# A change to a kernel

A Trainium2 kernel in raw Bass. Each change is traced through the code before it is run; then its result is given, and at the end why.

## The inputs

From the reference program:

~~~python
D_MODEL = 2048
BATCH = 1
SEQ = 256
DEPTH = 1
DEC_BATCH = 8
DEC_SEQ = 8
PAST_LEN = 2048
PAGE_SIZE = 128
NORM_EPS = 1e-6
RWKV_HEAD_DIM = 64
RWKV_WIDTH = D_MODEL // 2
RWKV_HEADS = RWKV_WIDTH // RWKV_HEAD_DIM
W_LORA = 96
A_LORA = 96
G_LORA = 256
RWKV_PROJ = 3 * RWKV_WIDTH + W_LORA + A_LORA + G_LORA
RWKV_GN_EPS = 64e-5
V_DIM = 128
MLA_WIDTH = D_MODEL - RWKV_WIDTH
MLA_HEADS = MLA_WIDTH // V_DIM
Q_LORA = 512
KV_LORA = 256
NOPE_DIM = 128
ROPE_DIM = 64
ROPE_THETA = 10000.0
MLA_SCALE = (NOPE_DIM + ROPE_DIM) ** -0.5
Q_BLOCK = 128
IN_PROJ = RWKV_PROJ + Q_LORA + KV_LORA + ROPE_DIM
MIX_WIDTH = RWKV_WIDTH + MLA_WIDTH
MEM_TOKENS = 256
MEM_HEADS = 4
MEM_HEAD_DIM = 128
MEM_WIDTH = MEM_HEADS * MEM_HEAD_DIM
MEM_SCALE = MEM_HEAD_DIM ** -0.5
N_GROUPS = 4
EXPERTS_PER_GROUP = 8
N_EXPERTS = N_GROUPS * EXPERTS_PER_GROUP
TOP_K = 2
EXPERT_FF = 512
MOE_BLOCK = 128
kernel_name = "hymba_rwkv7_mla_hmoe_step"
F32 = jnp.float32
~~~

The reference program's inputs, by name, type and shape:

~~~text
x_prompt: float32 [1, 256, 2048]
x_sample: float32 [8, 8, 2048]
mem_prompt: float32 [1, 256, 2048]
cache_kv_latent: float32 [1, 160, 128, 256]
cache_k_rope: float32 [1, 160, 128, 64]
cache_mem_k: float32 [1, 8, 256, 4, 128]
cache_mem_v: float32 [1, 8, 256, 4, 128]
state_rwkv: float32 [1, 8, 16, 64, 64]
state_rwkv_shift: float32 [1, 8, 3520]
page_table: int32 [8, 16]
ln_mix_g: float32 [1, 2048]
w_in: float32 [1, 2048, 4352]
rwkv_mu: float32 [1, 3520]
rwkv_w0: float32 [1, 1024]
rwkv_w_w2: float32 [1, 96, 1024]
rwkv_a0: float32 [1, 1024]
rwkv_w_a2: float32 [1, 96, 1024]
rwkv_w_g2: float32 [1, 256, 1024]
rwkv_k_k: float32 [1, 1024]
rwkv_k_a: float32 [1, 1024]
rwkv_r_k: float32 [1, 16, 64]
rwkv_gn_g: float32 [1, 1024]
rwkv_gn_b: float32 [1, 1024]
mla_q_norm_g: float32 [1, 512]
mla_w_qb: float32 [1, 512, 1536]
mla_kv_norm_g: float32 [1, 256]
mla_w_kvb: float32 [1, 256, 2048]
w_out: float32 [1, 2048, 2048]
ln_mem_g: float32 [1, 2048]
mem_norm_g: float32 [1, 2048]
w_mq: float32 [1, 2048, 512]
w_mk: float32 [1, 2048, 512]
w_mv: float32 [1, 2048, 512]
w_mo: float32 [1, 512, 2048]
ln_moe_g: float32 [1, 2048]
w_router_c: float32 [1, 2048, 4]
b_router_c: float32 [1, 4]
w_router_f: float32 [1, 2048, 32]
b_router_f: float32 [1, 32]
w_gate: float32 [1, 32, 2048, 512]
w_up: float32 [1, 32, 2048, 512]
w_down: float32 [1, 32, 512, 2048]
final_norm_g: float32 [2048]
~~~

## The kernel

This version passes the check below. Parts that the changes do not touch are left out, as marked.

~~~python
import math
from contextlib import ExitStack
import concourse.bass as bass
import numpy as np
from concourse import mybir
F32 = mybir.dt.float32
I32 = mybir.dt.int32
ALU = mybir.AluOpType
ACT = mybir.ActivationFunctionType
AX = mybir.AxisListType
D = 2048
DT = D // 128
SEQ, NB, ND = 256, 8, 8
TILE = (128, 128, NB * ND)
T = sum(TILE)
# ... lines 16 to 23 left out
MEM, MEMH = 256, 4
# ... lines 25 to 31 left out
CH = 32
SUB = 16
NCH = SEQ // CH
HP = 8
HD = 64
# ... lines 37 to 47 left out
TABLE_AT = {}
# ... lines 49 to 92 left out
class Shared:
    def __init__(self):
        self.finished = []
    def semaphore(self, nc, name):
        self.finished.append(nc.alloc_semaphore(name))
# ... lines 98 to 105 left out
    def vec(self, name):
        at, n = VECTOR_AT[name]
        return self.vectors[:, at:at + n]
    def table(self, name):
        at, n = TABLE_AT[name]
        return self.tables_sb[:, at:at + n]
def load_front(nc, d, S):
    with ExitStack() as ctx:
# ... lines 114 to 119 left out
        cleared = sem("cleared"); rows_in = sem("vec_in"); x_in = [sem(f"x_in{i}") for i in range(3)]; prev_in = sem("prev_in"); tables_in = sem("tables_in"); ident_in = sem("ident_in")
# ... lines 121 to 128 left out
        squares = [S.xh[:, :, :].rearrange("p t n -> p (t n)")[:, D * e:D * e + D] for e in (0, 1, 0)]
        with nc.Block() as block:
# ... lines 131 to 222 left out
            def _(dve):
                def scale(i):
                    n = TILE[i]
                    dve.wait_ge(rooted, i + 1)
                    dve.reciprocal(inv[0:n, i:i + 1], root[0:n, i:i + 1]).then_inc(inverted, 1)
                    dve.wait_ge(inverted, i + 1)
                    dve.wait_ge(raw_turned, 4 * i + 4)
                    dve.tensor_scalar(x[0:n, i, :], x[0:n, i, :], inv[0:n, i:i + 1], None, ALU.mult).then_inc(scaled, 1)
# ... lines 231 to 265 left out
def project_in(nc, d, S, outs):
    total = len(IN_TILES)
    MIXED = [s for s, (t, _, _) in enumerate(IN_TILES) if t < 28]
    with ExitStack() as ctx:
# ... lines 270 to 278 left out
        PAIR = 3 * T + E_W
        part = lambda i, n: lora[:, 2 * PAIR + T * i:2 * PAIR + T * i + n]
        cum, einv, bb = ([lora[:, PAIR * e + T * i:PAIR * e + T * i + T] for e in range(2)] for i in range(3))
# ... lines 282 to 289 left out
        high, low, done = sem("high"), sem("low"), sem("done"); parked = sem("xT_parked"); lora_in = sem("lora_in")
# ... lines 291 to 301 left out
        with nc.Block() as block:
# ... lines 303 to 386 left out
            def _(act):
# ... lines 388 to 420 left out
                for s, (t, c, m) in enumerate(IN_TILES):
# ... lines 422 to 434 left out
                    if s == 4:
# ... lines 436 to 438 left out
                        act.activation(S.sg[:, :, :], xw[:, 2:4, :], ACT.Sigmoid).then_inc(squashed, 1)
                    for n in Z_AT.get(s, ()):
# ... lines 441 to 444 left out
                        act.activation(o[:, n % 8, :], p_z[n % 2][:, 0:T], ACT.Sigmoid, bias=b[:, n % 8:n % 8 + 1]).then_inc(z_used, 1)
# ... lines 446 to 454 left out
            def _(dve):
# ... lines 456 to 462 left out
                def step(ins):
                    done_[0] += 1
                    ins.then_inc(chain, 1)
                    dve.wait_ge(chain, done_[0])
                def front(j):
# ... lines 468 to 472 left out
                    dve.tensor_tensor_scan(cum[e], S.table("carry"), S.lw[:, j, :], 0.0, ALU.mult, ALU.add).then_inc(cum_made, 1)
# ... lines 474 to 479 left out
                def finish_front(j):
# ... lines 481 to 489 left out
                    dve.scalar_tensor_tensor(S.a[:, j, :], bb[e], -1.0, S.a[:, j, :], ALU.mult, ALU.mult).then_inc(b_made, 1)
# ... lines 491 to 505 left out
                for s, (t, c, m) in enumerate(IN_TILES):
# ... lines 507 to 516 left out
                        dve.scalar_tensor_tensor(own[:, :, 0], S.prev[0:m, t, :], mu[0:m, t:t + 1], own[:, :, 0], ALU.mult, ALU.add).then_inc(mixed, 1)
                    elif t % 2:
                        dve.wait_ge(done, s + 1)
                        dve.wait_ge(other, t - 28)
                        dve.tensor_copy(dst[t], bank[0:m, 0:T]).then_inc(other, 1)
                    if s in starts:
                        front(starts[s])
# ... lines 524 to 529 stand in the diff
        uses += [(("D", q, h), "A") for h in range(2)]
    uses += [("DS", "V"), (("PT", 0), "A"), (("PT", 1), "A"), ("PTS", "A")]
    products = [((m, q), "V") for q in range(2) for m in ("Rk", "Rb", "Ak")] + [((m, "S"), "V") for m in ("Rk", "Rb", "Ak")]
    turns = [((f, n), "A") for f in ("v", "al") for n in range(5)]
    while products or turns:
        if products:
            (m, q), e = products.pop(0)
            uses += [((m, q), e)] if q == "S" else [((m, q, h), e) for h in range(2)]
        if turns:
            uses.append(turns.pop(0))
    uses += [((f, n), "A") for f in ("be", "ke") for n in range(5)]
    uses += [(("X0", p), "A") for p in range(5)]
    uses += [(("PB", 0), "V"), (("PB", 1), "V"), ("PBS", "V")]
    uses += [(("Y", j), "VA"[j % 2]) for j in range(HP)] + [(("YS", u), "VA"[u]) for u in range(2)]
    for q in range(2):
        uses += [(("Rh", q, x), "V") for x in range(2)] + [(("Yl", q, x), "A") for x in range(2)]
# ... lines 546 to 564 stand in the diff
        sem = lambda n: S.semaphore(nc, n)
        ident = S.ident
        X_W, SOLVE_W, TMP_W = 5120, HP * 576, 3840
        names = [("cum", FULL), ("epos", HP * 336), ("bb", FULL), ("tmp", TMP_W), ("einv", FULL), ("X", X_W), ("solve", SOLVE_W), ("st_in", 2048)]
        at = {n: sum(w for _, w in names[:i]) for i, (n, _) in enumerate(names)}
        S.arena = sb("rw_arena", [128, sum(w for _, w in names)])
        S.at_X, S.at_solve = at["X"], at["solve"]
        eall = S.eall
        def flat(n, off, w):
            return S.arena[:, at[n] + off:at[n] + off + w]
# ... lines 575 to 577 left out
        rho, be, ka, al, bend = r, a, S.kp, S.al, lw
# ... lines 579 to 585 left out
        tok = {"v": flat("einv", 0, FULL), "be": S.kp[:, :, :].rearrange("p j t -> p (j t)"), "ke": aflat}
        rows = {n: x[:, 0:2048].rearrange("p (m n) -> p m n", n=128) for n, x in tok.items()}
        rowsS = {n: x[:, 2048:2560].rearrange("p (j n) -> p j n", j=HP) for n, x in tok.items()}
        b_exp = vflat[:, 0:HP * 288].rearrange("p (j b n) -> p j b n", j=HP, b=4); k_exp = lwflat[:, 0:HP * 288].rearrange("p (j b n) -> p j b n", j=HP, b=4)
        Dl = flat("solve", 0, 1024).rearrange("p (t s) -> p t s", t=CH); Tm = flat("solve", 1024, 1024).rearrange("p (c s) -> p c s", c=CH); prod = flat("solve", 2048, 1024).rearrange("p (c s) -> p c s", c=CH)
        DlS = flat("solve", 3072, 256).rearrange("p (b t s) -> p b t s", b=4, t=8); TmS = flat("solve", 3328, 256).rearrange("p (b c s) -> p b c s", b=4, c=8)
        DSm = flat("solve", 3584, 256).rearrange("p (j s b) -> p j s b", j=HP, s=8); DSc = flat("solve", 3840, 256).rearrange("p (s m) -> p s m", s=8)
        mts = flat("solve", 0, HP * 576).rearrange("p (j b n) -> p j b n", j=HP, b=NB)
        S.mt = S.arena[:, at["cum"]:at["cum"] + 4096].rearrange("p (j c n) -> p j c n", j=HP, c=NCH)
        S.nn = S.arena[:, at["bb"]:at["bb"] + 4096].rearrange("p (c j n) -> p c j n", c=NCH, j=HP)
        assert at["epos"] == at["cum"] + FULL and HP * 336 >= 2560 and at["tmp"] == at["bb"] + FULL
        S.y = y = S.al
# ... lines 598 to 604 stand in the diff
        USES = head_uses()
        AT = {n: i for i, (n, _) in enumerate(USES)}
        count = lambda e, i: sum(e in x for _, x in USES[:i + 1])
        B = lambda n: bank[AT[n] % 8]
        filled = sem("rw_filled"); emptied = {"V": sem("rw_emptied_v"), "A": sem("rw_emptied_a")}
        names = ["bend_made", "kend_made", "cleared", "DS_summed", "multiplied", "solved", "b_exp_made", "k_exp_made", "mt_eye", "mts_eye", "g2_in", "biased", "g_maxed", "g_inverted", "scaled", "fin_out"]
        (bend_made, kend_made, cleared, DS_summed, multiplied, solved, b_exp_made, k_exp_made, mt_eye, mts_eye, g2_in, biased, g_maxed, g_inverted, scaled, fin_out) = (sem("rw_" + n) for n in names)
        st_loaded = [sem(f"rw_st_loaded{p}") for p in range(4)]
        st_stored = [sem("rw_st_stored_even"), sem("rw_st_stored_odd")]
# ... lines 614 to 622 stand in the diff
                for e in USES[i][1]:
                    pe.wait_ge(emptied[e], count(e, i))
        full_of = lambda eng, n: eng.wait_ge(filled, AT[n] + 1)
        empty_of = lambda eng, e, n: eng.wait_ge(emptied[e], count(e, AT[n]))
        with nc.Block() as block:
            @block.sync
            def _(sp):
                def load(p):
                    for jj in range(2):
                        for h in range(2):
                            sp.dma_start(st_in[p][64 * jj:64 * jj + 64, :, 64 * h:64 * h + 64], state[:, 4 * p + 2 * jj + h, :, :].rearrange("b v k -> v b k")).then_inc(st_loaded[p], 16)
                load(0)
                load(1)
                sp.wait_ge(filled, AT[("Y", 0)] + 1)
                load(2)
                sp.wait_ge(filled, AT[("Yl", 1, 1)] + 1)
                sp.wait_ge(k_exp_made, 2)
                load(3)
                sp.wait_ge(filled, AT[("N", 1, 3)] + 1)
                sp.dma_start(w_g2, d['rwkv_w_g2'][0].rearrange("(t p) n -> p t n", p=128)).then_inc(g2_in, 16)
                for j in range(HP):
                    sp.wait_ge(emptied["A"], count("A", AT[("st", j, 1)]))
# ... lines 645 to 647 left out
                sp.dma_start(outs[6][0, 0].rearrange("h v k -> v h k"), fin.rearrange("v (h k) -> v h k", h=16)).then_inc(fin_out, 16)
# ... lines 649 to 652 left out
            def _(pool):
                pool.memset(DSc, 0.0).then_inc(cleared, 1)
                pool.memset(Tm, 0.0).then_inc(cleared, 1)
                pool.memset(TmS, 0.0).then_inc(cleared, 1)
                pool.wait_ge(cleared, 3)
                pool.memset(Tm.rearrange("p c s -> p (c s)")[:, 0:CH * CH:CH + 1], 1.0).then_inc(cleared, 1)
                pool.memset(TmS.rearrange("p b c s -> p b (c s)")[:, :, 0:64:9], 1.0).then_inc(cleared, 1)
                pool.memset(gn_eps[:, :], GN_EPS).then_inc(cleared, 1)
                own = S.table("own4").unsqueeze(1).unsqueeze(3).to_broadcast([128, HP, 4, 64])
                empty_of(pool, "A", ("be", 4))
                pool.tensor_tensor(b_exp[:, :, :, 0:64], rowsS["be"].unsqueeze(2).to_broadcast([128, HP, 4, 64]), own, ALU.mult).then_inc(b_exp_made, 1)
                empty_of(pool, "A", ("ke", 4))
                pool.tensor_tensor(k_exp[:, :, :, 0:64], rowsS["ke"].unsqueeze(2).to_broadcast([128, HP, 4, 64]), own, ALU.mult).then_inc(k_exp_made, 1)
                empty_of(pool, "V", ("Rk", "S"))
                pool.tensor_copy(k_exp[:, :, :, 64:72], RkS_at.rearrange("p j (b t) -> p j b t", b=4)).then_inc(k_exp_made, 1)
                eye = S.table("eye2").unsqueeze(1).unsqueeze(1)
                pool.wait_ge(filled, AT["PBS"] + 1)
                for u in range(2):
                    js = slice(4 * u, 4 * u + 4)
                    pool.tensor_tensor(mts[:, js, :, 0:64], eye.to_broadcast([128, 4, NB, 64]), eall[:, js, 1, :].unsqueeze(3).to_broadcast([128, 4, NB, 64]), ALU.mult).then_inc(mts_eye, 1)
                pool.wait_ge(filled, AT[("Rh", 0, 0)])
                for u in range(2):
                    js = slice(4 * u, 4 * u + 4)
                    pool.tensor_tensor(S.mt[:, js, :, :], eye.to_broadcast([128, 4, NCH, 64]), eall[:, js, 0, :].unsqueeze(3).to_broadcast([128, 4, NCH, 64]), ALU.mult).then_inc(mt_eye, 1)
                for u in range(2):
                    js = slice(4 * u, 4 * u + 4)
                    pool.tensor_copy(mts[:, js, :, 64:72], rho[:, js, SEQ:T].rearrange("p j (b t) -> p j b t", b=NB)).then_inc(mts_eye, 1)
            @block.tensor
            def _(pe):
                def both(m, q, lhs, rhs):
                    for h in range(2):
                        free(pe, (m, q, h))
                    for jj in range(4):
                        j = 4 * q + jj
                        for i in range(2):
                            for x, h in ((0, 0), (1, 1), (1, 0), (0, 1)):
                                hk, t = slice(64 * h, 64 * h + 64), slice(128 * i + 64 * x, 128 * i + 64 * x + 64)
                                ins = pe.matmul(B((m, q, h))[64 * x:64 * x + 64, 128 * jj + 64 * i:128 * jj + 64 * i + 64], lhs[hk, j, t], rhs[hk, j, t], start=True, stop=True)
                                if jj == 3 and i == 1 and (x, h) in ((1, 0), (0, 1)):
                                    ins.then_inc(filled, 1)
                def sample(n, lhs, rhs):
                    free(pe, n)
                    for j in range(HP):
                        for x in range(2):
                            for h in range(2):
                                hk, t = slice(64 * h, 64 * h + 64), slice(SEQ + 32 * x, SEQ + 32 * x + 32)
                                ins = pe.matmul(B(n)[64 * h + 32 * x:64 * h + 32 * x + 32, 32 * j:32 * j + 32], lhs[hk, j, t], rhs[hk, j, t], start=True, stop=True)
                    ins.then_inc(filled, 1)
                def turn(f, n, x):
# ... lines 702 to 705 left out
                    else:
                        for j in range(HP):
                            for h in range(2):
                                hk = slice(64 * h, 64 * h + 64)
# ... lines 710 to 714 left out
                for u in range(2):
                    free(pe, ("PT", u))
                    empty_of(pe, "A", ("D", 1, 1))
                    for s in range(16 * u, 16 * u + 16):
                        for g in range(4):
                            gg = slice(32 * g, 32 * g + 32)
# ... lines 721 to 724 left out
                for s in range(8):
                    for g in range(4):
                        gg = slice(32 * g, 32 * g + 32)
# ... lines 728 to 746 left out
                for p in range(4):
# ... lines 748 to 756 left out
                    ins.then_inc(filled, 1)
                free(pe, ("X0", 4))
                for j in range(HP):
                    for g in range(4):
                        gg = slice(32 * g, 32 * g + 32)
                        ins = pe.matmul(B(("X0", 4))[gg, 64 * j:64 * j + 64], AkS[gg, j, :], rowsS["v"][gg, j, :], start=True, stop=True)
                ins.then_inc(filled, 1)
                pe.wait_ge(solved, CH - 1)
                for u in range(2):
                    free(pe, ("PB", u))
                    for t in range(16 * u, 16 * u + 16):
                        for g in range(4):
                            gg = slice(32 * g, 32 * g + 32)
                            ins = pe.matmul(B(("PB", u))[gg, 32 * (t % 16):32 * (t % 16) + 32], Tm[gg, :, t], ident[gg, gg], start=True, stop=True)
                    ins.then_inc(filled, 1)
                free(pe, "PBS")
                for t in range(8):
                    for g in range(4):
                        gg = slice(32 * g, 32 * g + 32)
                        ins = pe.matmul(B("PBS")[gg, 8 * t:8 * t + 8], TmS[gg, :, :, t].rearrange("p b c -> p (b c)"), ident[gg, 32 * g:32 * g + 8], start=True, stop=True)
                ins.then_inc(filled, 1)
                empty_of(pe, "V", "PBS")
                empty_of(pe, "A", ("X0", 4))
                for j in range(HP):
# ... lines 781 to 787 left out
                    ins.then_inc(filled, 1)
                for u in range(2):
                    free(pe, ("YS", u))
                    for jj in range(4):
                        for g in range(4):
                            gg = slice(32 * g, 32 * g + 32)
                            ins = pe.matmul(B(("YS", u))[gg, 128 * jj:128 * jj + 128], TTS[gg, 4 * u + jj, :], XS[gg, 4 * u + jj, :], start=True, stop=True)
                    ins.then_inc(filled, 1)
                def responses(n, q, terms):
                    for x in range(2):
                        free(pe, (n, q, x))
                    for jj in range(4):
                        for i in range(2):
                            m = 2 * (4 * q + jj) + i
                            o = 128 * jj + 64 * i
                            for z, (lhs, rhs) in enumerate(terms):
                                for x, h in ((1, 1), (0, 0), (0, 1), (1, 0)):
                                    hk, xx = slice(64 * h, 64 * h + 64), slice(64 * x, 64 * x + 64)
                                    ins = pe.matmul(B((n, q, x))[hk, o:o + 64], lhs(xx, m, h), rhs[xx, h, m, :], start=(z == 0), stop=(z == len(terms) - 1))
                                    if (jj, i, z) == (3, 1, len(terms) - 1) and x != h:
                                        ins.then_inc(filled, 1)
                def maps_of(n, q, terms):
                    for g in range(4):
                        free(pe, (n, q, g))
                    for jj in range(4):
                        for i in range(2):
                            m = 2 * (4 * q + jj) + i
                            o = 128 * jj + 64 * i
                            for z, (lhs, rhs) in enumerate(terms):
                                for h in range(2):
                                    hk = slice(64 * h, 64 * h + 64)
                                    for g in range(4):
                                        gg = slice(32 * g, 32 * g + 32)
                                        ins = pe.matmul(B((n, q, g))[hk, o:o + 64], lhs(gg, m, h), rhs(gg, m, h), start=(z == 0), stop=(z == len(terms) - 1))
                                        if (jj, i, z, h) == (3, 1, len(terms) - 1, 1):
                                            ins.then_inc(filled, 1)
# ... lines 824 to 831 left out
                for q in range(2):
                    maps_of("M", q, [(Ya, row("be"))])
                    maps_of("N", q, [(row("be"), Yv), (row("ke"), row("v"))])
                def maps(j):
                    free(pe, ("sig", j))
                    pe.wait_ge(st_loaded[j // 2], 64)
                    jj = slice(64 * (j % 2), 64 * (j % 2) + 64)
                    for b in range(NB):
                        ins = pe.transpose(B(("sig", j))[:, 64 * b:64 * b + 64], st_in[j // 2][jj, b, :], ident[jj, jj])
# ... lines 841 to 846 stand in the diff
                        ins.then_inc(filled, 1)
                def states(j):
# ... lines 849 to 864 stand in the diff
                pe.wait_ge(b_exp_made, 1)
                pe.wait_ge(k_exp_made, 2)
                def chain(c):
                    free(pe, ("ch", c))
                    empty_of(pe, "V", ("ch", c - 1) if c >= 2 else ("M", 1, 3))
                    if c == 1:
                        empty_of(pe, "A", ("N", 1, 3))
                    for j in range(HP):
                        for h in range(2):
                            hk = slice(64 * h, 64 * h + 64)
                            ins = pe.matmul(B(("ch", c))[hk, 64 * j:64 * j + 64], S.mt[hk, j, c, :], S.nn[hk, c - 1, j, :], start=True, stop=True)
                    ins.then_inc(filled, 1)
                def outputs(c):
                    free(pe, ("yp", c))
                    for j in range(HP):
                        for h in range(2):
                            hk = slice(64 * h, 64 * h + 64)
                            ins = pe.matmul(B(("yp", c))[hk, CH * j:CH * j + CH], S.nn[hk, c - 1, j, :], rho[hk, j, CH * c:CH * c + CH], start=True, stop=True)
# ... lines 883 to 935 stand in the diff
                for q in range(2):
                    for h in range(2):
                        full_of(act, ("D", q, h))
                        done(act.copy(D_[:, h, 8 * q:8 * q + 8, :].rearrange("p m n -> p (m n)"), B(("D", q, h))[:, :]))
                for u in range(2):
                    full_of(act, ("PT", u))
# ... lines 942 to 973 left out
                        done(ins)
                def state(j):
                    if j >= 2:
                        act.wait_ge(st_stored[j % 2], 32 * (j // 2))
                    for n in range(2):
                        full_of(act, ("st", j, n))
# ... lines 980 to 1009 stand in the diff
                def front_ends(q):
                    e = eall[:, 4 * q:4 * q + 4, :, :]
                    for dst, src, made in ((bend, be, bend_made), (kend, ka, kend_made)):
                        dve.tensor_tensor(pv(dst, q), pv(src, q), e[:, :, 0, :].unsqueeze(3).to_broadcast([128, 4, NCH, CH]), ALU.mult)
                        dve.tensor_tensor(sv(dst, q), sv(src, q), e[:, :, 1, :].unsqueeze(3).to_broadcast([128, 4, NB, ND]), ALU.mult).then_inc(made, 1)
                dve.wait_ge(cleared, 6)
# ... lines 1016 to 1037 left out
                def solve(t, dst, coefficients, known, tmp):
                    k_[0] += 1
                    dve.tensor_tensor(tmp, known, coefficients, ALU.mult).then_inc(multiplied, 1)
# ... lines 1041 to 1043 left out
                for t in range(1, 8):
                    solve(t, TmS[:, :, 0:t, t], DlS[:, :, t, 0:t].unsqueeze(2).to_broadcast([128, 4, t, t]), TmS[:, :, 0:t, 0:t], small[:, :, 0:t, 0:t]).then_inc(DS_summed, 1)
                    dve.wait_ge(DS_summed, t + 1)
                for t in range(1, CH):
                    solve(t, Tm[:, 0:t, t], Dl[:, t, 0:t].unsqueeze(1).to_broadcast([128, t, t]), Tm[:, 0:t, 0:t], prod[:, 0:t, 0:t]).then_inc(solved, 1)
# ... lines 1049 to 1073 left out
                        done(ins)
                for q in range(2):
                    dve.wait_ge(mt_eye, q + 1)
                    for g in range(4):
                        full_of(dve, ("M", q, g))
                        for i in range(2):
# ... lines 1080 to 1123 stand in the diff
        ps = lambda n, s=(128, 512): ctx.enter_context(nc.psum_tensor(n, list(s), F32))
        sem = lambda n: S.semaphore(nc, n)
        w_qb = S.w_qb
        w_ukT = sb("w_ukT", [128, MH, KVL]); w_rope = sb("w_rope", [128, MH // 2, 4, 2 * ROPE]); paired = sem("rope_weights_paired")
        q_nope = sb("q_nope", [128, MH, T]); q_raw = sb("q_raw", [128, MH // 2, T])
        turned_q = sb("turned_q", [128, 2, T]); plain_q = sb("plain_q", [128, 2, T]); turned_k = sb("turned_k", [64, T]); sin_k = sb("sin_k", [64, T])
        sums = sb("feature_sums", [128, 2, T]); root = sb("feature_root", [128, 2, T]); inv = sb("feature_inv", [128, 2, T]); cos_q = sb("cos_q", [128, T]); sin_q = sb("sin_q", [128, T])
        squares = S.q_lat[:, 0, 0:6, :]
        bank = [ps(f"p_proj{i}") for i in range(4)]; p_rot = [ps("p_rot0"), ps("p_rot1")]; p_tok = [ps("p_tok0"), ps("p_tok1")]
# ... lines 1133 to 1139 left out
        outputs = []
# ... lines 1141 to 1146 left out
        with nc.Block() as block:
# ... lines 1148 to 1166 left out
            def _(pe):
                def free(k):
                    if k >= 4:
                        pe.wait_ge(copied[by[k - 4]], nth[k - 4])
                def rotate(j):
# ... lines 1172 to 1174 left out
                    pe.matmul(p_rot[(j + 1) % 2][:, 0:T], S.table("rot"), q_raw[:, j, :], start=True, stop=True).then_inc(rotated, 1)
                pe.matmul(p_rot[0][0:64, 0:T], S.table("rot")[0:64, 0:64], S.kr[:, :], start=True, stop=True).then_inc(rotated, 1)
                for x in range(2):
                    pe.wait_ge(sums_made, x + 1)
                    pe.matmul(p_tok[x][:, 0:T], S.table("ones"), sums[:, x, :], start=True, stop=True).then_inc(summed, 1)
# ... lines 1180 to 1233 left out
            def _(dve):
# ... lines 1235 to 1247 left out
                def rope(j):
# ... lines 1249 to 1253 left out
                    for x in range(2):
                        half = slice(64 * x, 64 * x + 64)
# ... lines 1256 to 1435 left out
    S.pages = sb("page_numbers", [1, NB * NPG], I32)
    S.lat = [sb(f"lat{i}", [128, NPG, KVL]) for i in range(NBUF)]; S.rope = [sb(f"rope{i}", [128, NPG, ROPE]) for i in range(NBUF)]
    S.table_in = S.semaphore(nc, "page_table_in"); S.sp_in = [S.semaphore(nc, f"pages_in_sp{i}") for i in range(NBUF)]; S.pool_in = [S.semaphore(nc, f"pages_in_pool{i}") for i in range(NBUF)]
# ... lines 1439 to 1449 left out
def mla_sample(nc, d, S):
    with ExitStack() as ctx:
# ... lines 1452 to 1477 left out
        with nc.Block() as block:
# ... lines 1479 to 1494 left out
            def _(pe):
# ... lines 1496 to 1564 left out
                def first():
# ... lines 1566 to 1588 left out
            def _(dve):
# ... lines 1590 to 1593 left out
                def body(b, par, it):
# ... lines 1595 to 1600 left out
                    st = lambda k, half=0: stat[64 * half:64 * half + 64, k:k + 1]
# ... lines 1602 to 1634 left out
                def first():
# ... lines 1636 to 1639 left out
            def _(act):
# ... lines 1641 to 1643 left out
                def first():
# ... lines 1645 to 1765 left out
        squares = spare[:, D:D + 4 * T]; total, part = squares[:, 0:2 * T], squares[:, 2 * T:4 * T]
        mem_k = spare[:, D + 4 * T:D + 4 * T + 1024].rearrange("p (i n) -> p i n", i=2); x_root, x_inv = (spare[:, D + 4 * T + 1024 + T * i:D + 4 * T + 1024 + T * i + T] for i in range(2))
        mem_ss = sb("mem_ss", [128, 2, 2]); mem_sum = sb("mem_sum", [128, 2]); mem_root = sb("mem_root", [128, 2]); mem_inv = sb("mem_inv", [128, 2])
        bank = [ctx.enter_context(nc.psum_tensor(f"mi_bank{i}", [128, 512], F32)) for i in range(8)]
# ... lines 1770 to 1962 left out
        S.wmo_in = [sem(f"wmo_in{i}") for i in range(4)]
# ... lines 1964 to 2119 left out
    before = sum(n for _, _, n in S.still_parts[g][:k])
    at, first, n = S.still_parts[g][k]
    sp.dma_start(at[:, FF * first:FF * first + FF * n], w_granule(d, 4 + g % 2, STILLS[g // 2])[:, FF * before:FF * before + FF * n]).then_inc(S.still_in[g], 16)
def still_tile(S, g, t):
    for at, first, n in S.still_parts[g]:
# ... lines 2125 to 2128 left out
    T = S.T
# ... lines 2130 to 2134 left out
        w_router, bias, xT, ident = S.w_router, S.router_bias, S.xT, S.ident
        x2 = [S.w[4][:, 0:D], S.w[4][:, D:2 * D], S.w[5][:, 0:D]]; gains = S.w[5][:, D:2 * D]
        w_gained = sb("w_router_gained", [128, DT, NG + NE]); logitsT = sb("logits_T", [NG + NE, T])
        squares = S.tables_sb[:, TABLE_AT["centre"][0] + MEMH * T:TABLE_AT["centre"][0] + MEMH * T + 3 * 512].rearrange("p (i n) -> p i n", i=3); ss = sb("x2_ss", [128, 3, 4]); ssum = sb("x2_ssum", [128, 3]); root = sb("x2_root", [128, 3]); inv = sb("x2_inv", [128, 3])
# ... lines 2139 to 2150 left out
        before = S.tables_sb[:, TABLE_W - 128:TABLE_W]
# ... lines 2152 to 2160 left out
        chain = sem("route_chain"); positions = sem("positions"); sel_ready = sem("sel_ready"); parked = sem("parked")
# ... lines 2162 to 2655 left out
def build(nc, d, outs):
    with ExitStack() as ctx:
        sb = lambda n, s, t=F32: ctx.enter_context(nc.sbuf_tensor(n, s, t))
        sem = lambda n: ctx.enter_context(nc.semaphore(n))
        S = Shared()
        S.T = T
        S.x2_dram = nc.dram_tensor("x2_dram", [T, D], F32).ap()
        S.xT_dram = nc.dram_tensor("xT_dram", [128, DT * T], F32).ap()
        S.tables_sb = sb("tables_sb", [128, TABLE_W]); S.vectors = sb("vectors", [128, 256]); S.eps = sb("eps", [128, 1])
        S.ident = S.table("ident")
        S.slot_of = sb("slot_of", [128, 2 * SL]); S.no_row = sb("no_row", [128, 1]); S.row_base = sb("row_base", [128, 1]); S.row_of = sb("row_of", [128, 3, NE, 4])
        S.pos_of = sb("pos_of", [128, 3, NE + 1]); S.most = sb("most", [128, 1], I32); S.shift = sb("shift", [128, 1])
        S.shifted = sem("shifted"); S.w_in = [sem(f"w_in_e{g}") for g in range(6)]
# ... lines 2669 to 2676 left out
        S.qa, S.kv, S.kr, S.k, S.sg, S.st_out = part(128, 4, T), part(128, 2, T), part(64, T), part(128, 8, T), part(128, 2, T), part(128, 512)
        at[0] = 0
        S.mem_kT, S.mem_v, S.mem_q = part(128, MEMH, MEM), part(128, 2, 512), part(128, MEMH, T)
        S.mem_o = S.tables_sb[:, TABLE_AT["centre"][0]:TABLE_AT["centre"][0] + MEMH * T].rearrange("p (h n) -> p h n", h=MEMH)
        S.o_lat = low[:, 0:2 * MH * T].rearrange("p (c h n) -> p c h n", c=2, h=MH)
        S.probT_s = low[:, 2 * MH * T:2 * MH * T + 1024].rearrange("p (j n) -> p j n", j=8)
        S.h3 = low[:, :].rearrange("p (i t q) -> p i t q", i=3, t=DT)
        with ExitStack() as c1:
            sb1 = lambda n, s, t=F32: c1.enter_context(nc.sbuf_tensor(n, s, t))
# ... lines 2686 to 2755 left out
~~~

## The check

Each version is built for the chip and then run in the instruction-level simulator with its race detector on. The run must end, and the outputs must be finite and agree with the reference within bounds. A version can fail by a data race, a semaphore race, a deadlock, NaN or inf, wrong values, a read of memory that it has not written, or a refusal by the build. The simulator fills memory that was never written with NaN and refuses most reads of bytes that still belong to an earlier tile.

## Change 1, to the kernel above

~~~diff
--- before.py
+++ after.py
@@ -524,6 +524,9 @@
                     if s - 3 in starts:
                         finish_front(starts[s - 3])
 FULL = HP * T
+CHAIN = [(1, 0), (2, 3), (4, 5), (6, 7)] + [(0, 0)] * 5
+FIN_ROUND = 4
+GATES = [(), (0,), (1,), (2,), (3,), (4,), (5, 6), (7,), ()]
 def head_uses():
     uses = []
     for q in range(2):
@@ -546,19 +549,31 @@
     for q in range(2):
         uses += [(("M", q, g), "V") for g in range(4)] + [(("N", q, g), "A") for g in range(4)]
     for c in range(HP + 1):
-        if 1 <= c < NCH:
-            uses.append((("ch", c), "V"))
+        first, second = CHAIN[c]
+        if c == FIN_ROUND:
+            uses += [(("fin", 0), "A"), (("fin", 1), "A")]
+        if c >= FIN_ROUND and c < HP:
+            uses.append((("cen", c - FIN_ROUND), "VA"))
+        if first and c >= 1:
+            uses.append((("ch", first), "V"))
         if c < HP:
             uses += [(("sig", c), "A"), (("mts", c, 0), "V"), (("mts", c, 1), "V")]
-        if 1 <= c < NCH:
-            uses.append((("yp", c), "V"))
+        if first and c == 0:
+            uses.append((("ch", first), "V"))
+        if first:
+            uses.append((("yp", first), "V"))
+        if second:
+            uses.append((("ch", second), "V"))
+        if c >= FIN_ROUND and c < HP:
+            uses.append((("gs", c - FIN_ROUND), "A"))
         if c >= 1:
             uses += [(("st", c - 1, 0), "A"), (("st", c - 1, 1), "A")]
-        if 1 <= c <= 5:
-            uses.append((("gate", c - 1), "A"))
-    uses += [(("fin", 0), "A"), (("fin", 1), "A")]
-    for q in range(2):
-        uses += [(("cen", q, c), "VA") for c in range(3)] + [(("gs", q), "A")] + [(("gi", q, c), "V") for c in range(3)]
+        if second:
+            uses.append((("yp", second), "V"))
+        if c >= FIN_ROUND and c < HP:
+            uses.append((("gi", c - FIN_ROUND), "V"))
+        uses += [(("gate", j), "A") for j in GATES[c]]
+    uses += [(("cen", 4), "VA"), (("gs", 4), "A"), (("gi", 4), "V")]
     return uses
 def rwkv_heads(nc, d, S, outs, sb):
     with ExitStack() as ctx:
@@ -598,7 +613,7 @@
         sig0 = [flat("tmp", 2560 + 512 * i, 512) for i in range(2)];
         st_in = [x.rearrange("p (b n) -> p b n", b=NB) for x in (flat("st_in", 0, 1024), flat("st_in", 1024, 1024), S.arena[:, at["cum"] + 4096:at["cum"] + 5120], flat("tmp", 1536, 1024))]
         w_g2 = flat("X", 0, 2048).rearrange("p (t n) -> p t n", t=2); fin = flat("X", 2048, 1024)[0:64, :]
-        gate = tok["be"]; sqg = tok["ke"]; cen = [flat("tmp", 0, 1280), flat("bb", 0, 1280)]; inv_g = [flat("tmp", 1280 + 80 * i, 40)[0:64, :] for i in range(2)]
+        gate = tok["be"].rearrange("p (j t) -> p j t", j=HP); sqg = tok["ke"]; cen = [flat("bb", 512 * i, 512) for i in range(5)]; inv_g = [flat("tmp", 1280 + 16 * i, 16)[0:64, :] for i in range(5)]
         gn_eps = sb("gn_eps", [64, 1])
         st_out = [S.st_out, flat("einv", 0, 512)]
         bank = [ctx.enter_context(nc.psum_tensor(f"hb{i}", [128, 512], F32)) for i in range(8)]
@@ -614,9 +629,8 @@
         state = d['state_rwkv'][0]; state_out = outs[10][0]
         pv = lambda x, q: x[:, 4 * q:4 * q + 4, 0:SEQ].rearrange("p j (c t) -> p j c t", t=CH)
         sv = lambda x, q: x[:, 4 * q:4 * q + 4, SEQ:T].rearrange("p j (c t) -> p j c t", t=ND)
-        half = lambda x, q: x[:, 4 * q:4 * q + 4, :]
-        CHUNKS = ((0, 512), (512, 512), (1024, 256))
-        flat_half = lambda x, q: half(x, q).rearrange("p j t -> p (j t)")
+        piece = lambda x, p: x[:, 2 * p:2 * p + 2, 0:SEQ] if p < 4 else x[:, :, SEQ:T]
+        cut = lambda x, p: x.rearrange("p (j t) -> p j t", j=2 if p < 4 else HP)
         def free(pe, n):
             i = AT[n] - 8
             if i >= 0:
@@ -841,6 +855,7 @@
                     ins.then_inc(filled, 1)
                     for n in range(2):
                         free(pe, ("mts", j, n))
+                    for n in range(2):
                         for h in range(2):
                             gg = slice(64 * h + 32 * n, 64 * h + 32 * n + 32)
                             ins = pe.matmul(B(("mts", j, n))[64 * h:64 * h + 64, 0:288], XS[gg, j, 64:128], b_exp[gg, j, :, :].rearrange("p b n -> p (b n)"), start=True, stop=True)
@@ -849,16 +864,17 @@
                     empty_of(pe, "A", ("sig", j))
                     for n in range(2):
                         free(pe, ("st", j, n))
+                    for left, right in ((XS[:, :, 0:64], b_exp), (rowsS["v"], k_exp)):
+                        for n in range(2):
+                            for h in range(2):
+                                gg, hk = slice(64 * h + 32 * n, 64 * h + 32 * n + 32), slice(64 * h, 64 * h + 64)
+                                pe.matmul(B(("st", j, n))[hk, 0:288], left[gg, j, :], right[gg, j, :, :].rearrange("p b n -> p (b n)"), start=(right is b_exp), stop=False)
+                    for n in range(2):
                         empty_of(pe, "V", ("mts", j, n))
-                        for h in range(2):
-                            gg, hk = slice(64 * h + 32 * n, 64 * h + 32 * n + 32), slice(64 * h, 64 * h + 64)
-                            out = B(("st", j, n))
-                            pe.matmul(out[hk, 0:288], XS[gg, j, 0:64], b_exp[gg, j, :, :].rearrange("p b n -> p (b n)"), start=True, stop=False)
-                            pe.matmul(out[hk, 0:288], rowsS["v"][gg, j, :], k_exp[gg, j, :, :].rearrange("p b n -> p (b n)"), start=False, stop=False)
                         for b in range(4):
                             for h in range(2):
                                 hk = slice(64 * h, 64 * h + 64)
-                                ins = pe.matmul(out[hk, 72 * b:72 * b + 72], sig0[j % 2][hk, 64 * (4 * n + b):64 * (4 * n + b) + 64], mts[hk, j, 4 * n + b, :], start=False, stop=(b == 3))
+                                ins = pe.matmul(B(("st", j, n))[hk, 72 * b:72 * b + 72], sig0[j % 2][hk, 64 * (4 * n + b):64 * (4 * n + b) + 64], mts[hk, j, 4 * n + b, :], start=False, stop=(b == 3))
                         ins.then_inc(filled, 1)
                 empty_of(pe, "V", ("YS", 0))
                 empty_of(pe, "A", ("YS", 1))
@@ -883,53 +899,69 @@
                     ins.then_inc(filled, 1)
                 sg = S.sg
                 gate_w = lambda t, j: w_g2[:, t, 128 * j:128 * j + 128]
-                def gates(n):
-                    free(pe, ("gate", n))
+                def gates(j):
+                    free(pe, ("gate", j))
                     pe.wait_ge(g2_in, 16)
-                    o = 512 * n
-                    while o < 512 * n + 512:
-                        j, x = o // T, o % T
-                        w = min(T - x, 512 * n + 512 - o)
-                        for t in range(2):
-                            ins = pe.matmul(B(("gate", n))[:, o - 512 * n:o - 512 * n + w], gate_w(t, j), sg[:, t, x:x + w], start=(t == 0), stop=(t == 1))
-                        o += w
+                    for t in range(2):
+                        ins = pe.matmul(B(("gate", j))[:, 0:T], gate_w(t, j), sg[:, t, :], start=(t == 0), stop=(t == 1))
+                    ins.then_inc(filled, 1)
+                def finals():
+                    empty_of(pe, "V", ("ch", NCH - 1))
+                    for u in range(2):
+                        free(pe, ("fin", u))
+                        for j in range(4 * u, 4 * u + 4):
+                            ins = pe.transpose(B(("fin", u))[0:64, 128 * (j % 4):128 * (j % 4) + 128], S.nn[:, NCH - 1, j, :], ident)
+                        ins.then_inc(filled, 1)
+                def centre(p):
+                    free(pe, ("cen", p))
+                    if p == 4:
+                        empty_of(pe, "A", ("st", HP - 1, 1))
+                    else:
+                        empty_of(pe, "V", ("yp", NCH - 1))
+                    pe.matmul(B(("cen", p))[:, :], S.table("centre"), piece(y, p), start=True, stop=True).then_inc(filled, 1)
+                def spread(p):
+                    free(pe, ("gs", p))
+                    empty_of(pe, "A", ("cen", p))
+                    for e in range(8):
+                        ins = pe.matmul(B(("gs", p))[0:64, 2 * e:2 * e + 2], sqg[:, 512 * p + 64 * e:512 * p + 64 * e + 64], S.table("headsum")[:, 0:128:64], start=True, stop=True)
+                    ins.then_inc(filled, 1)
+                def inverses(p):
+                    free(pe, ("gi", p))
+                    pe.wait_ge(g_inverted, p + 1)
+                    for e in range(8):
+                        for h in range(2):
+                            ins = pe.matmul(B(("gi", p))[64 * h:64 * h + 64, 64 * e:64 * e + 64], inv_g[p][:, 2 * e + h:2 * e + h + 1].to_broadcast([64, 64]), ident[0:64, 0:64], start=True, stop=True)
                     ins.then_inc(filled, 1)
                 for c in range(HP + 1):
-                    if 1 <= c < NCH:
-                        chain(c)
+                    first, second = CHAIN[c]
+                    p = c - FIN_ROUND if FIN_ROUND <= c < HP else None
+                    if c == FIN_ROUND:
+                        finals()
+                    if p is not None:
+                        centre(p)
+                    if first and c >= 1:
+                        chain(first)
                     if c < HP:
                         maps(c)
-                    if 1 <= c < NCH:
-                        outputs(c)
+                    if first and c == 0:
+                        chain(first)
+                    if first:
+                        outputs(first)
+                    if second:
+                        chain(second)
+                    if p is not None:
+                        spread(p)
                     if c >= 1:
                         states(c - 1)
-                    if 1 <= c <= 5:
-                        gates(c - 1)
-                empty_of(pe, "V", ("ch", NCH - 1))
-                for u in range(2):
-                    free(pe, ("fin", u))
-                    for j in range(4 * u, 4 * u + 4):
-                        ins = pe.transpose(B(("fin", u))[0:64, 128 * (j % 4):128 * (j % 4) + 128], S.nn[:, NCH - 1, j, :], ident)
-                    ins.then_inc(filled, 1)
-                empty_of(pe, "V", ("yp", NCH - 1))
-                empty_of(pe, "A", ("st", HP - 1, 1))
-                yf = y.rearrange("p j t -> p (j t)")
-                for q in range(2):
-                    for c, (o, w) in enumerate(CHUNKS):
-                        free(pe, ("cen", q, c))
-                        pe.matmul(B(("cen", q, c))[:, 0:w], S.table("centre"), yf[:, 1280 * q + o:1280 * q + o + w], start=True, stop=True).then_inc(filled, 1)
-                    free(pe, ("gs", q))
-                    empty_of(pe, "A", ("cen", q, 2))
-                    for e in range(20):
-                        ins = pe.matmul(B(("gs", q))[0:64, 2 * e:2 * e + 2], sqg[:, 1280 * q + 64 * e:1280 * q + 64 * e + 64], S.table("headsum")[:, 0:128:64], start=True, stop=True)
-                    ins.then_inc(filled, 1)
-                    pe.wait_ge(g_inverted, q + 1)
-                    for c, (o, w) in enumerate(CHUNKS):
-                        free(pe, ("gi", q, c))
-                        for e in range(o // 64, (o + w) // 64):
-                            for h in range(2):
-                                ins = pe.matmul(B(("gi", q, c))[64 * h:64 * h + 64, 64 * e - o:64 * e - o + 64], inv_g[q][:, 2 * e + h:2 * e + h + 1].to_broadcast([64, 64]), ident[0:64, 0:64], start=True, stop=True)
-                        ins.then_inc(filled, 1)
+                    if second:
+                        outputs(second)
+                    if p is not None:
+                        inverses(p)
+                    for j in GATES[c]:
+                        gates(j)
+                centre(4)
+                spread(4)
+                inverses(4)
             @block.scalar
             def _(act):
                 done = lambda ins: ins.then_inc(emptied["A"], 1)
@@ -980,30 +1012,36 @@
                         src = B(("st", j, n))[:, 0:288].rearrange("p (b n) -> p b n", b=4)
                         act.copy(st_out[j % 2][:, 256 * n:256 * n + 256].rearrange("p (b n) -> p b n", b=4), src[:, :, 0:64])
                         done(act.copy(y[:, j, SEQ + 32 * n:SEQ + 32 * n + 32].rearrange("p (b t) -> p b t", b=4), src[:, :, 64:72]))
-                def centred(q):
-                    for c, (o, w) in enumerate(CHUNKS):
-                        full_of(act, ("cen", q, c))
-                        done(act.activation(sqg[:, 1280 * q + o:1280 * q + o + w], B(("cen", q, c))[:, 0:w], ACT.Square))
-                    full_of(act, ("gs", q))
-                    done(act.activation(inv_g[q], B(("gs", q))[0:64, 0:40], ACT.Sqrt, bias=gn_eps[:, :], scale=1.0 / HD))
+                def squares(p):
+                    full_of(act, ("cen", p))
+                    done(act.activation(sqg[:, 512 * p:512 * p + 512], B(("cen", p))[:, :], ACT.Square))
+                def roots(p):
+                    full_of(act, ("gs", p))
+                    done(act.activation(inv_g[p], B(("gs", p))[0:64, 0:16], ACT.Sqrt, bias=gn_eps[:, :], scale=1.0 / HD))
+                act.wait_ge(cleared, 6)
                 for c in range(HP + 1):
+                    p = c - FIN_ROUND if FIN_ROUND <= c < HP else None
+                    if c == FIN_ROUND:
+                        for u in range(2):
+                            full_of(act, ("fin", u))
+                            done(act.copy(fin[:, 512 * u:512 * u + 512], B(("fin", u))[0:64, :]))
+                    if p is not None:
+                        squares(p)
                     if c < HP:
                         full_of(act, ("sig", c))
                         done(act.copy(sig0[c % 2], B(("sig", c))[:, :]))
+                    if p is not None:
+                        roots(p)
                     if c >= 1:
                         state(c - 1)
-                    if 1 <= c <= 5:
-                        full_of(act, ("gate", c - 1))
-                        done(act.copy(gate[:, 512 * c - 512:512 * c], B(("gate", c - 1))[:, :]))
-                    if c == 0:
-                        for j in range(HP):
+                    for j in GATES[c]:
+                        full_of(act, ("gate", j))
+                        done(act.copy(gate[:, j, :], B(("gate", j))[:, 0:T]))
+                    if c < FIN_ROUND:
+                        for j in (2 * c, 2 * c + 1):
                             act.activation(k[:, j, :], k[:, j, :], ACT.Identity, bias=S.vec('gn_b')[:, j:j + 1]).then_inc(biased, 1)
-                for q in range(2):
-                    full_of(act, ("fin", q))
-                    done(act.copy(fin[:, 512 * q:512 * q + 512], B(("fin", q))[0:64, :]))
-                act.wait_ge(cleared, 6)
-                centred(0)
-                centred(1)
+                squares(4)
+                roots(4)
             @block.vector
             def _(dve):
                 done = lambda ins: ins.then_inc(emptied["V"], 1)
@@ -1080,44 +1118,60 @@
                             o = S.mt[:, 4 * q:4 * q + 4, 4 * i + g, :]
                             ins = dve.tensor_tensor(o, o, B(("M", q, g))[:, :].rearrange("p (j i n) -> p j i n", j=4, i=2)[:, :, i, :], ALU.add)
                         done(ins)
+                def link(c):
+                    full_of(dve, ("ch", c))
+                    o = S.nn[:, c, :, :].rearrange("p j n -> p (j n)")
+                    done(dve.tensor_tensor(o, o, B(("ch", c))[:, :], ALU.add))
+                def output(c):
+                    full_of(dve, ("yp", c))
+                    o = y[:, :, CH * c:CH * c + CH]
+                    done(dve.tensor_tensor(o, o, B(("yp", c))[:, 0:256].rearrange("p (j t) -> p j t", j=HP), ALU.add))
+                def hold(p):
+                    full_of(dve, ("cen", p))
+                    done(dve.tensor_copy(cen[p], B(("cen", p))[:, :]))
+                def invert(p):
+                    empty_of(dve, "A", ("gs", p))
+                    dve.reciprocal(inv_g[p], inv_g[p]).then_inc(g_inverted, 1)
+                def normalise(p):
+                    full_of(dve, ("gi", p))
+                    empty_of(dve, "V", ("cen", p))
+                    done(dve.tensor_tensor(cen[p], cen[p], B(("gi", p))[:, :], ALU.mult))
+                    dve.wait_ge(biased, HP)
+                    empty_of(dve, "V", ("gi", p))
+                    js = (2 * p, 2 * p + 1) if p < 4 else range(HP)
+                    ts = slice(0, SEQ) if p < 4 else slice(SEQ, T)
+                    for i, j in enumerate(js):
+                        x = cut(cen[p], p)[:, i, :]
+                        dve.scalar_tensor_tensor(x, x, S.vec('gn_g')[:, j:j + 1], k[:, j, ts], ALU.mult, ALU.add).then_inc(scaled, 1)
+                    empty_of(dve, "A", ("gate", js[-1]))
+                    dve.wait_ge(scaled, 2 * p + len(js))
+                    dve.tensor_tensor(piece(S.r, p), cut(cen[p], p), piece(gate, p), ALU.mult)
                 dve.wait_ge(mts_eye, 4)
-                for c in range(HP):
-                    if c >= 1:
-                        full_of(dve, ("ch", c))
-                        o = S.nn[:, c, :, :].rearrange("p j n -> p (j n)")
-                        done(dve.tensor_tensor(o, o, B(("ch", c))[:, :], ALU.add))
-                    for n in range(2):
-                        full_of(dve, ("mts", c, n))
-                        o = mts[:, c, 4 * n:4 * n + 4, :].rearrange("p b n -> p (b n)")
-                        done(dve.tensor_tensor(o, o, B(("mts", c, n))[:, 0:288], ALU.add))
-                    if c >= 1:
-                        full_of(dve, ("yp", c))
-                        o = y[:, :, CH * c:CH * c + CH]
-                        done(dve.tensor_tensor(o, o, B(("yp", c))[:, 0:256].rearrange("p (j t) -> p j t", j=HP), ALU.add))
-                def normalise(q):
-                    for c, (o, w) in enumerate(CHUNKS):
-                        full_of(dve, ("cen", q, c))
-                        empty_of(dve, "A", ("cen", q, c))
-                        done(dve.tensor_copy(cen[q][:, o:o + w], B(("cen", q, c))[:, 0:w]))
-                    empty_of(dve, "A", ("gs", q))
-                    dve.reciprocal(inv_g[q], inv_g[q]).then_inc(g_inverted, 1)
-                def scale(q):
-                    empty_of(dve, "V", ("cen", q, 2))
-                    for c, (o, w) in enumerate(CHUNKS):
-                        full_of(dve, ("gi", q, c))
-                        done(dve.tensor_tensor(cen[q][:, o:o + w], cen[q][:, o:o + w], B(("gi", q, c))[:, 0:w], ALU.mult))
-                    dve.wait_ge(biased, HP)
-                    empty_of(dve, "V", ("gi", q, 2))
-                    for jj in range(4):
-                        x = cen[q][:, T * jj:T * jj + T]
-                        dve.scalar_tensor_tensor(x, x, S.vec('gn_g')[:, 4 * q + jj:4 * q + jj + 1], k[:, 4 * q + jj, :], ALU.mult, ALU.add).then_inc(scaled, 1)
-                    empty_of(dve, "A", ("gate", 4))
-                    dve.wait_ge(scaled, 4 * q + 4)
-                    dve.tensor_tensor(flat_half(S.mix, q), cen[q], gate[:, 1280 * q:1280 * q + 1280], ALU.mult)
-                normalise(0)
-                scale(0)
-                normalise(1)
-                scale(1)
+                for c in range(HP + 1):
+                    first, second = CHAIN[c]
+                    p = c - FIN_ROUND if FIN_ROUND <= c < HP else None
+                    if p is not None:
+                        hold(p)
+                    if first and c >= 1:
+                        link(first)
+                    if c < HP:
+                        for n in range(2):
+                            full_of(dve, ("mts", c, n))
+                            o = mts[:, c, 4 * n:4 * n + 4, :].rearrange("p b n -> p (b n)")
+                            done(dve.tensor_tensor(o, o, B(("mts", c, n))[:, 0:288], ALU.add))
+                    if first and c == 0:
+                        link(first)
+                    if first:
+                        output(first)
+                    if second:
+                        link(second)
+                        output(second)
+                    if p is not None:
+                        invert(p)
+                        normalise(p)
+                hold(4)
+                invert(4)
+                normalise(4)
 def mla_project(nc, d, S, outs):
     with ExitStack() as ctx:
         sb = lambda n, s, t=F32: ctx.enter_context(nc.sbuf_tensor(n, s, t))
~~~

### Trace

1. Hunks in order.
- Constants `CHAIN`, `FIN_ROUND = 4` and `GATES` are added.
- `head_uses` gets a new order of bank uses: two chain links per round, and `fin`, `cen`, `gs`, `gi` moved into rounds 4 to 7 with piece 4 after the loop.
- `gate` becomes a 3-D view of `tok["be"]`. `cen` becomes five 512-wide slices of `bb`. `inv_g` becomes five 16-wide slices at `tmp` 1280.
- `piece` and `cut` replace `half`, `CHUNKS` and `flat_half`.
- `maps` takes both `free` waits first. `states` issues the b_exp and k_exp products for both banks before the sig0 products.
- The PE tail becomes `gates(j)`, `finals`, `centre`, `spread` and `inverses` inside the rounds.
- ACT gets `squares`, `roots`, early `fin` copies, spread-out `biased` work and an earlier wait on `cleared`.
- DVE gets `link`, `output`, `hold`, `invert` and `normalise`. The final product goes to `S.r` instead of `S.mix`.

2. Does the order of uses match the PE program?
- Round 0: sig0, mts, mts, ch1, yp1. PE runs `maps(0)`, `chain(1)`, `outputs(1)`.
- Round 1: ch2, sig1, mts, mts, yp2, ch3, st0, st0, yp3, gate0. PE runs chain(2), maps(1), outputs(2), chain(3), states(0), outputs(3), gates(0).
- Round 4: fin0, fin1, cen0, sig4, mts, mts, gs0, st3, st3, gi0, gate3. PE runs finals, centre(0), maps, spread, states, inverses, gates(3).
- Tail: cen4, gs4, gi4.
All of these match, so `AT` agrees with the order of increments of `filled`.

3. Do the `emptied` counts match?
- ACT in round 4 does fin, fin, cen0, sig4, gs0, st, st, gate3, which is the order of the A entries.
- DVE in round 1 does link(2), mts, mts, output(2), link(3), output(3). In round 4 it does cen0, mts, mts, gi0. Both match the V entries.
Each count is raised by one engine in its own order.

4. Can the rounds deadlock? The tight case is round 6, where `normalise(2)` waits for gate 5, which PE issues after gi2. Counting from cen2 as 0: sig 1, mts 2 and 3, gs 4, st 5 and 6, gi 7, gate5 8, gate6 9. gate5 needs cen2 released, done at the round's start by ACT and DVE. gate6 needs sig6 released. `normalise` releases gi before it reaches its gate wait. In round 7 gate7 needs only cen3. `inverses` waits for `g_inverted`, which needs only gs emptied by ACT. No cycle appears. Round 0 puts link(1) after the mts adds on DVE, the same order as PE.

5. Does `cen` in `bb` destroy `S.nn`? `nn` chunk c lies at `bb` 512c, so `cen[p]` covers chunk p. `cen[0]` is first written after centre(0), which follows yp7 in round 3 on PE. MATMULs complete in order, so all reads of chunks 0 to 6 are over. `inv_g` lies at `bb` offsets 3840 to 3920, inside chunk 7 (3584 to 4096). Its first write, `roots(0)`, waits for gs0, which comes after the transposes of `finals`. These overlaps close.

6. Is `fin` at X 2048 to 3072 safe in round 4, while XS is still read up to round 8? X holds 5120 columns: 2 × 16 × 128 = 4096 for prefill and 1024 for XS. The definition lines are left out. w_g2 already occupied 0 to 2048 while XS was live, so a contiguous 4096-column block next to XS puts XS at 4096. No overlap is shown.

7. `gate` overwrites rows of "be", and `sqg` overwrites rows of "ke". Their last PE readers are the M and N maps. Their pool readers end at `b_exp_made` and the first `k_exp_made`, for which PE waits before the rounds. Gate 7 (2240 to 2560) and squares(4) (2048 to 2560) come later, so both are ordered.

8. Does the write to `S.r` hit live rho? The prefill part is read last by yp7, before cen0. The sample part is read by pool, and DVE waits `mts_eye` 4. Whether `S.mix` names the same bytes as `S.r` is in left-out lines, so this stays open.

9. Does `states` still accumulate properly? In each bank and 64-partition half, the b_exp product has `start=True`, then k_exp and the sig0 products add. `start=(right is b_exp)` is true once per n and h, on different banks or quadrants. The sums stay intact.

10. Are the counts and shapes of normalise right? `scaled` reaches 2, 4, 6, 8, then 16; the wait is `2 * p + len(js)`, giving 2, 4, 6, 8, 16. `biased` reaches 8 by round 3. `piece(y, p)` is [128, 2, 256] or [128, 8, 64], 512 elements against a [128, 512] bank. Whether the builder accepts unequal rank is not shown. spread and inverses use 16 columns and 8 × 64, which fit.

11. Who reads the cen bank, and when? ACT: `full_of(act, ("cen", p))`, then Square from `B(("cen", p))`. DVE: `full_of(dve, ("cen", p))`, then `dve.tensor_copy(cen[p], B(("cen", p))[:, :])`. The removed block had `empty_of(dve, "A", ("cen", q, c))` between the fill and the copy, and `hold` has no such wait. Is there an indirect order? For p = 0, DVE has just finished output(7) and ACT its fin copies; each then waits only for the same `filled` value. For p = 4, ACT comes from state(7) and DVE from normalise(3), again with no link. The two reads cover all 512 columns and all four quadrants of one bank, with nothing between them. The Trainium skill's PSUM page says that ScalarE and VectorE reading the same bank and quadrant together is a collision, reads against reads included, with mostly wrong data. Every other printed PSUM use has one consumer, so this is the only pair of this kind.

12. Weighing. Banks, counts, semaphores and arena overlaps close. The strongest fault is the dropped wait in `hold`: one `filled` increment releases both engines onto the cen bank, in all five pieces. Lesser doubts are the `S.r` name and the 3-D moving operand. The forecast is a PSUM bank conflict between ACT's Square and DVE's copy, first at cen 0. The remaining doubt is whether the detector treats two reads as a conflict.

Verdict before the run: it fails with a data race (chance of passing: 30 in 100).

### Result

The version failed with a data race.

~~~text
PsumBankConflict: PSUM bank conflict (core 0): Activation READ(hb2) and the earlier DVE READ(hb2) both use PSUM bank 2, partitions 0-31, and nothing orders them: the earlier instruction is DVE instruction #418 and engine Activation is only synchronized with DVE instructions through #417.
Prior Instruction I-6371 : DVE TensorCopy wait:S[rw_filled]>=123 out=[dt.float32@rw_arena_set+5248:[[25984, 128], [1, 512]]] in=[dt.float32@hb2_set:[[512, 128], [1, 512]]]  update:S[rw_emptied_v]++1
Current Instruction I-6000 : ACT Activation wait:S[rw_filled]>=123 out=[dt.float32@rw_va_set+2560:[[5120, 128], [1, 512]]] in=[dt.float32@hb2_set:[[512, 128], [1, 512]], 0, 1, 0] func=ActivationFunctionType.Square  update:S[rw_emptied_a]++1
~~~

## Trying a fix

Step 11 found this. Both instructions wait only for `rw_filled` >= 123: use 122, bank `hb2`, thus `cen` 0. DVE #418 is the copy to `rw_arena_set+5248`; ACT's Square is synchronized only through #417. `hold` must again wait for ACT's release; `squares` and all other banks stay.

~~~diff
--- before.py
+++ after.py
@@ -1129,4 +1129,5 @@
                 def hold(p):
                     full_of(dve, ("cen", p))
+                    empty_of(dve, "A", ("cen", p))
                     done(dve.tensor_copy(cen[p], B(("cen", p))[:, :]))
                 def invert(p):
~~~

With the wait, DVE reads each `cen` bank only after ACT's Square has finished, in all five pieces. ACT reaches `squares(p)` without needing `hold(p)`: earlier gates and inverses depend only on previous pieces, so no cycle appears. No bank use or count changes. What remains is a second fault behind this one, chiefly whether `S.r` names the bytes that `S.mix` named, and the hidden wait before the `fin` store. Chance of passing: 88 in 100.

The patched version passed the check.

The pass confirms that ordering the two reads removes the reported conflict and that no second fault the simulator can see stood behind it; the patched version was not run on a chip. The wait cures the fault for all five pieces, since `hold` serves each. DVE's copy, and the DVE work that follows it, now come after ACT's Square of the same piece. No other printed place needs the same mend.

## Why change 1 failed

The deciding rule comes from the message and from the Trainium skill's PSUM page: two engines on one bank and quadrant collide, reads against reads included. Before the change, `empty_of(dve, "A", ("cen", q, c))` kept these two reads apart. The page reports error 1004 and mostly wrong data for overlapping reads, so a chip would be harmed where they overlap in time. This kernel on a chip: not run.

The trace in hindsight. Step 11 decided it, with the right pair, the right missing wait and piece 0 first. Step 6 rested on left-out lines and a guess at the layout of X. Steps 8 and 10 left open the name `S.r` against `S.mix` and the operand of unequal rank. The patched version keeps all three and passes, which settles them for the simulator. The doubt in step 12, whether two reads count as a conflict, is settled by the message: they do.

To carry over. When a rewrite splits or moves a block in which two different engines access the same PSUM bank and quadrant, reads included, check that a wait on completion, direct or through other engines, still orders one access after the other, since a shared wait on the producer orders neither against the other.
